# A change to a kernel

A Trainium2 kernel in raw Bass. Each change is traced through the code before it is run; then its result is given, and at the end why.

## The inputs

From the reference program:

~~~python
D_MODEL = 1024
BATCH = 1
SEQ = 256
DEPTH = 2
DEC_BATCH = 1
DEC_SEQ = 64
PAST_LEN = 512
CHUNK = 64
POOL_WINDOWS = (2, 4, 8, 16)
N_POOL_GROUPS = len(POOL_WINDOWS)
POOL_GW = D_MODEL // N_POOL_GROUPS
POOL_BUF = max(POOL_WINDOWS) - 1
WINDOW = 128
N_BACK = WINDOW // CHUNK
HEAD_DIM = 64
N_HEADS = D_MODEL // HEAD_DIM
N_KV_HEADS = 4
GROUP = N_HEADS // N_KV_HEADS
D_FF = 7 * D_MODEL // 2
N_EXPERTS = 8
TOP_K = 2
PLE_DIM = 256
EPS = 1e-6
N_A = DEPTH // 2
N_B = DEPTH - N_A
N_DENSE = (DEPTH + 1) // 2
N_MOE = DEPTH // 2
NEG = -1e30
kernel_name = 'yoco_pool_swa_sink_stream_step'
_drawn_inputs = setup_inputs
def setup_inputs(seed: int = 0) -> dict:
    key = jax.random.key(seed)
    ks = iter(jax.random.split(key, 40))
    f32 = jnp.float32
    def nrm(shape, scale=1.0):
        return jax.random.normal(next(ks), shape, f32) * scale
    kv_buf = _kv_buf_len()
    kvw = N_KV_HEADS * HEAD_DIM
    qw = N_HEADS * HEAD_DIM
    return {
        'x_prompt': nrm((BATCH, SEQ, D_MODEL)),
        'x_sample': nrm((DEC_BATCH, DEC_SEQ, D_MODEL)),
        'state_pool': nrm((N_A, DEC_BATCH, POOL_BUF, D_MODEL)),
        'cache_k': nrm((DEC_BATCH, kv_buf, N_KV_HEADS, HEAD_DIM)),
        'cache_v': nrm((DEC_BATCH, kv_buf, N_KV_HEADS, HEAD_DIM)),
        'p_prompt': nrm((DEPTH, BATCH, SEQ, PLE_DIM)),
        'p_sample': nrm((DEPTH, DEC_BATCH, DEC_SEQ, PLE_DIM)),
        'g_mix': 1.0 + nrm((DEPTH, D_MODEL), 0.05),
        'g_ffn': 1.0 + nrm((DEPTH, D_MODEL), 0.05),
        'g_ple': 1.0 + nrm((DEPTH, D_MODEL), 0.05),
        'g_kv': 1.0 + nrm((D_MODEL,), 0.05),
        'g_final': 1.0 + nrm((D_MODEL,), 0.05),
        'w_pool': nrm((N_A, N_POOL_GROUPS, POOL_GW, POOL_GW), POOL_GW ** -0.5),
        'pool_scale': 1.0 + nrm((N_A, D_MODEL), 0.1),
        'w_q': nrm((N_B, D_MODEL, qw), D_MODEL ** -0.5),
        'b_q': nrm((N_B, qw), 0.02),
        'w_k': nrm((D_MODEL, kvw), D_MODEL ** -0.5),
        'b_k': nrm((kvw,), 0.02),
        'w_v': nrm((D_MODEL, kvw), D_MODEL ** -0.5),
        'b_v': nrm((kvw,), 0.02),
        'w_o': nrm((N_B, qw, D_MODEL), qw ** -0.5),
        'sinks': nrm((N_B, N_HEADS), 0.5),
        'w1_dense': nrm((N_DENSE, D_MODEL, D_FF), D_MODEL ** -0.5),
        'w3_dense': nrm((N_DENSE, D_MODEL, D_FF), D_MODEL ** -0.5),
        'w2_dense': nrm((N_DENSE, D_FF, D_MODEL), D_FF ** -0.5),
        'w_router': nrm((N_MOE, D_MODEL, N_EXPERTS), D_MODEL ** -0.5),
        'b_router': nrm((N_MOE, N_EXPERTS), 0.01),
        'w1_moe': nrm((N_MOE, N_EXPERTS, D_MODEL, D_FF), D_MODEL ** -0.5),
        'w3_moe': nrm((N_MOE, N_EXPERTS, D_MODEL, D_FF), D_MODEL ** -0.5),
        'w2_moe': nrm((N_MOE, N_EXPERTS, D_FF, D_MODEL), D_FF ** -0.5),
        'w_ple_proj': nrm((DEPTH, PLE_DIM, D_MODEL), PLE_DIM ** -0.5),
        'w_ple_gate': nrm((DEPTH, D_MODEL, D_MODEL), D_MODEL ** -0.5),
    }
def setup_inputs(seed=0):
    import zlib
    import numpy as np
    out = dict(_drawn_inputs(seed))
    spreads = {}
    factors = {'g_ple': 2.957, 'b_q': 8.0, 'b_k': 3.053, 'sinks': 34.518, 'b_router': 4.858, 'b_v': 2.674}
    for name, (base, spread) in spreads.items():
        noise = np.random.default_rng([zlib.crc32(name.encode()), seed]).standard_normal(out[name].shape)
        drawn = base * np.exp(spread * noise) if base else spread * noise
        out[name] = __import__('jax').numpy.asarray(drawn.astype(out[name].dtype))
    for name, factor in factors.items():
        out[name] = (out[name] * factor).astype(out[name].dtype)
    return out
~~~

## The kernel

This version passes the check below. Parts that the changes do not touch are left out, as marked.

~~~python
import concourse.bass as bass
from concourse import mybir
from contextlib import ExitStack
F32 = mybir.dt.float32
F32R = mybir.dt.float32r
BF16 = mybir.dt.bfloat16
I32 = mybir.dt.int32
U32 = mybir.dt.uint32
ALU = mybir.AluOpType
ACT = mybir.ActivationFunctionType
AX = mybir.AxisListType
P = 128
D, TP, TS = 1024, 256, 64
T = TP + TS
KC = D // P
# ... lines 16 to 39 left out
SEQ = [("g", 0), ("u", 0)]
# ... lines 41 to 57 left out
def build(nc, A):
    ctx = ExitStack()
    with ctx:
# ... lines 61 to 64 left out
        PS = ctx.enter_context(nc.psum_tensor("PS", [P, 8, 512], F32))
        raw = sb("raw", [P, NRAW, UNIT])
        Sh, Sl = sb("Sh", [P, NSPL, UNIT], F32R), sb("Sl", [P, NSPL, UNIT], F32R)
        NA = 12 * T
        Ah, Al = sb("Ah", [P, NA], F32R), sb("Al", [P, NA], F32R)
# ... lines 70 to 110 left out
        y_dram = nc.dram_tensor("y_dram", (T + P, D), F32, kind="Internal").ap()
        rows_dram = nc.dram_tensor("rows_dram", (T, D), F32, kind="Internal").ap()
        cnt = sb("cnt", [1, 4])
        extra = sb("extra", [1, 1], I32)
        def view(t, a, n, k=None):
            v = t[:, a:a + n]
            return v if k is None else v.rearrange("p (k n) -> p k n", k=k)
        sq3 = view(sq, 0, KC * T, KC)
        Ah3, Al3 = view(Ah, 0, KC * T, KC), view(Al, 0, KC * T, KC)
        PA = (KC * T, 3072)
        xrows, hrows = view(G, 0, 3 * D, 3), view(G, 3 * D, 3 * D, 3)
        gB = view(G, 6 * D, D)
        steady, first = view(G, 7 * D, 4 * BAND, 4), view(G, 7 * D + 4 * BAND, 4 * BAND, 4)
        tail, head = view(G, 7 * D + 8 * BAND, 4 * TS, 4), view(G, 7 * D + 8 * BAND + 4 * TS, 16)
        ssq, std3, rs = view(st, 16, 3), view(st, 19, 3), view(st, 22, 3)
        sg, gmt = view(sq, 0, 2 * T, 2), view(sq, 2 * T, 2 * T, 2)
        rstd2 = rstd[:, None, :].broadcast_to([P, 2, T])
        def operand(a, s, c):
            return view(a, KC * T + T * c, T) if s == 3 and c < 3 else view(a, T * c, T)
        guT = view(G, 0, FC * T, FC)
        GUOFF = [2 * T * n for n in (5, 0, 1, 2, 5, 0, 2, 5)]
        sig, gtm, ep3s = view(G, 0, 2 * T, 2), view(G, 2 * T, 2 * T, 2), (view(G, 4 * T, KC * T, KC), sq3)
        xw, yrows = view(G, 4 * T, KC * T, KC), view(G, 12 * T, 3 * D, 3)
# ... lines 134 to 136 left out
        qT = view(G, 0, KC * T, KC)
        kTt = view(G, KC * T, 2 * NKEY, 2)
        vv = view(G, KC * T + 2 * NKEY, 1024, 4)
        pb0 = KC * T + 2 * NKEY + 1024
        pp = view(G, pb0, 4 * 384, 4)
        psm = view(G, pb0 + 4 * 384, 512, 2)
        vT = view(sq, 0, 2 * T, 2)
        pTr = view(sq, 0, 2048, 4)
        hrow = view(G, pb0, 3 * D, 3)
        xrow = view(G, FC * T - D, D)
        yrow = view(G, pb0 - 640, D)
        yback = view(G, FC * T - 4 * D, 3 * D, 3)
        sgm, gum = view(G, 0, 1024, 2), view(G, 1024, 1024, 2)
        yout = hT[:, :, :].rearrange("p k t -> p (k t)")[:, 0:1024]
        xgh, xgl = view(Ah, 0, KC * P, KC), view(Al, 0, KC * P, KC)
        gth, gtl = view(Ah, 1024, 1024, 8), view(Al, 1024, 1024, 8)
# ... lines 153 to 167 left out
        h_ready, hh_ready, hl_ready = sem("h_ready"), sem("hh_ready"), sem("hl_ready")
# ... lines 169 to 179 left out
        hrow_done, hrow_ready = sem("hrow_done"), sem("hrow_ready")
# ... lines 181 to 183 left out
        P_ready, gath_done, xh_ready, xl_ready, slots_done, gs_ready = (sem(n) for n in (
            "P_ready", "gath_done", "xh_ready", "xl_ready", "slots_done", "gs_ready"))
# ... lines 186 to 280 left out
        def _(pool):
# ... lines 282 to 332 left out
            def gather_rows(count):
                pool.wait_ge(ix_ready, count)
# ... lines 335 to 375 left out
        def _(act):
# ... lines 377 to 380 left out
            def hi(q, r=0):
# ... lines 382 to 384 left out
                for o in (0, UNIT // 2):
                    nc.scalar.activation(Sh[:, q % NSPL, o:o + UNIT // 2], raw[:, q % NRAW, o:o + UNIT // 2], ACT.Copy).then_inc(hi_ready, 1)
# ... lines 387 to 401 left out
            def weighted(g, k, c0, c1):
                out = hT if k == 4 else xw
                for c in range(c0, c1):
                    act.wait_ge(x_ready, KC * (k - 1) + c + 1)
                    nc.scalar.activation(out[:, c, :], xT[:, c, :], ACT.Copy, scale=vec[:, g, c:c + 1]).then_inc(h_ready, 1)
            def high_g(s, g, k, c0=0, c1=KC):
                for c in range(c0, c1):
                    act.wait_ge(x_ready, KC * (k - 1) + (c | (k == 1)) + 1)
                    nc.scalar.activation(operand(Ah, s, c), xT[:, c, :], ACT.Copy, scale=vec[:, g, c:c + 1]).then_inc(hh_ready, 1)
# ... lines 411 to 419 left out
            for c in range(KC):
                act.wait_ge(band_done, c + 1)
                nc.scalar.activation(Ah3[:, c, :], PS[:, c, 0:T], ACT.Copy).then_inc(hh_ready, 1)
# ... lines 423 to 434 left out
            def high_gu(d, src):
                o = GUOFF[d]
                nc.scalar.activation(view(Ah, o, 2 * T), src, ACT.Copy).then_inc(gh_ready, 1)
# ... lines 438 to 465 left out
            nc.scalar.activation(view(Ah, PA[0], 2 * T), pT[:, :], ACT.Copy).then_inc(ph_ready, 1)
            def embedding(layer, q, n):
# ... lines 468 to 472 left out
                nc.scalar.activation(ep3s[layer][:, c, :], PS[:, EBANK[n] if layer else c, 0:T], ACT.Copy).then_inc(eple_ready, 1)
            def gate_phase(layer, k, s, g, q, r, ahead):
# ... lines 475 to 499 left out
                if layer:
# ... lines 501 to 504 left out
                    for t in range(3):
                        r = TS if t == 2 else P
                        act.wait_ge(hrow_done, 7 + t)
                        nc.scalar.activation(yrows[0:r, t, 0:512], PS[0:r, t, :], ACT.Copy, scale=rsc[0:r, t:t + 1]).then_inc(yfirst_ready, 1)
# ... lines 509 to 534 left out
            nc.scalar.activation(view(Ah, PA[1], 2 * T), pT[:, :], ACT.Copy).then_inc(ph_ready, 1)
# ... lines 536 to 554 left out
                nc.scalar.activation(st[:, o + 20:o + 25], st[:, o + 10:o + 15], ACT.Exp).then_inc(exp_done, 1)
            def high_o(j):
                act.wait_ge(pv_done, j + 1)
                nc.scalar.activation(Ah3[:, j, :], PS[:, PVBANK[j % 2], 0:T], ACT.Copy).then_inc(oh_ready, 1)
            table(ACT.Exp)
            query(0)
            query(1)
            query(2)
            exps(0)
            exps(1)
            query(3)
            for j in range(KC):
                if 1 <= j < KC - 1:
                    exps(j + 1)
                for n in range(2):
                    act.wait_ge(pT_done, 2 * j + n + 1)
                    nc.scalar.activation(pTr[:, 2 * (j % 2) + n, :], PS[:, 5 + n, :], ACT.Copy).then_inc(pT_ready, 1)
                if j:
                    high_o(j - 1)
            high_o(KC - 1)
            hi(Q_O + 2)
            table(ACT.Sqrt)
            hi(Q_O + 3)
            def row_copy(t, half):
                r, o = TS if t == 2 else P, 512 * half
                act.wait_ge(hrow_done, 3 * half + t + 1)
                nc.scalar.activation(hrow[0:r, t, o:o + 512], PS[0:r, RBANK[t], :], ACT.Copy).then_inc(hrow_ready, 1)
            for u in range(4):
                for c in (2 * u, 2 * u + 1):
                    squares(4, c, c + 1)
                    weighted(G_FFN1, 4, c, c + 1)
                    if c == 6:
                        for t in range(3):
                            row_copy(t, 0)
                if u < 2:
                    hi(Q_O + u + 4)
            act.wait_ge(part_logits, 1)
            nc.scalar.activation(std[:, :], PS[:, 7, 0:T], ACT.Copy).then_inc(part_moved, 1)
            row_copy(0, 1)
            root_columns(4)
            row_copy(1, 1)
            row_copy(2, 1)
            table(ACT.Exp)
            act.wait_ge(top_ready, 1)
            nc.scalar.activation(rt[:, :, 1], rt[:, :, 0], ACT.Exp).then_inc(gexp_ready, 1)
# ... lines 600 to 606 stand in the diff
            high_x(0, 1)
            high_x(1, 2)
            embedding(1, Q_EMB, KC - 1)
            hi(Q_O + 7)
            act.wait_ge(routed, 1)
            m = act.value_load(extra[0:1, 0:1], min_val=0, max_val=2)
            def turn(at, last):
                def high_t(b):
                    act.wait_ge(t_done, at(NBK) + (b + 1))
                    nc.scalar.activation(view(Ah, 1024 + 512 * (b % 2), 512), PS[:, 0, :], ACT.Copy).then_inc(th_ready, 1)
                for n in range(NU):
                    kind, b = SEQ[n // 2]
                    if n % 2 and kind == "g":
                        if b == 0:
                            act.wait_ge(gs_ready, at(1) + 1)
                        act.wait_ge(unit_done, at(NU) + (Q_MOE + n + 1))
                        nc.scalar.activation(sgm[:, b % 2, :], PS[:, 2 + 2 * (b % 2), :], ACT.Silu, scale=gs[:, 1:2]).then_inc(msilu_done, 1)
                    if n % 2 == 0 and kind == "u" and b:
                        high_t(b - 1)
                    if n == NU - 4:
                        if not last:
                            high_x(0, at(2) + 3)
                            high_x(1, at(2) + 4)
                        high_t(NBK - 1)
                    if n == NU - 1:
                        if not last:
                            act.wait_ge(unit_done, at(NU) + (Q_MOE + NU))
                            act.wait_ge(y_summed, at(16) + 64)
                        for hf in range(2):
                            if last:
                                if hf:
                                    act.wait_ge(unit_done, at(NU) + (Q_MOE + NU))
                                else:
                                    act.wait_ge(yhalf_done, 1)
                                nc.scalar.activation(yout[:, 512 * hf:512 * hf + 512], PS[:, 6 + hf, :], ACT.Copy, scale=gs[:, 0:1]).then_inc(yh_ready, 1)
                            else:
                                nc.scalar.activation(yrow[:, 512 * hf:512 * hf + 512], PS[:, 6 + hf, :], ACT.Copy,
                                                     scale=gs[:, 0:1]).then_inc(y_ready, 1)
                    if not last or n < NU - 1:
                        hi(Q_MOE + n + NSPL, at(RND))
            with act.Fori(0, m * NE + (NE - 1)) as i:
                turn(lambda k: i * k, False)
            turn(lambda k: m * (NE * k) + (NE - 1) * k, True)
            end = m * (NE * RND) + (NE - 1) * RND
            gate_phase(1, 5, 5, G_PLE1, Q_MOE + NU - 1, end, False)
        @block.tensor
        def _(pe):
# ... lines 654 to 723 left out
            def chunk_by_chunk(q, banks, s, left=None):
                w = [tuple(unit(q + n, KC)) for n in range(len(banks))]
                for k in range(KC):
                    pe.wait_ge(hl_ready, KC * s + k + 1)
                    for (wh, wl), bank in zip(w, banks):
                        for f in range(2):
                            last = mm3(PS[:, bank + f, 0:T], wh[:, k, P * f:P * f + P], wl[:, k, P * f:P * f + P], operand(Ah, s, k), operand(Al, s, k),
# ... lines 731 to 763 left out
            def down_unit(d, r=0):
# ... lines 765 to 767 left out
                gh, gl = view(Ah, o, 2 * T, 2), view(Al, o, 2 * T, 2)
# ... lines 769 to 780 left out
            def embed(layer, q, ns):
                wh, wl = unit(q, 2)
                pe.wait_ge(pl_ready, layer + 1)
                pAh, pAl = (view(x, PA[layer], 2 * T, 2) for x in (Ah, Al))
                for n in ns:
# ... lines 786 to 789 left out
                    elif n < 3:
                        pe.wait_ge(h_ready, KC)
# ... lines 792 to 796 left out
                        last = mm3(PS[:, bank, 0:T], wh[:, i, P * c:P * c + P], wl[:, i, P * c:P * c + P], pAh[:, i, :], pAl[:, i, :], i == 0, i == 1)
                    last.then_inc(unit_done if n == KC - 1 else part_done, 1)
            def gate_phase(layer, k, s, q, r):
                order = ORDS[layer]
                if not layer:
                    embed(layer, q, range(KC))
                for u in range(4):
                    wh, wl = unit(q + 1 + u, KC, r)
                    if layer and u == 0:
                        pe.wait_ge(eple_ready, KC * layer + max(order.index(0), order.index(1)) + 1)
                        for kk in range(KC):
                            pe.wait_ge(hl_ready, KC * s + kk + 1)
                            for f in range(2):
                                done = mm3(PS[:, f, 0:T], wh[:, kk, P * f:P * f + P], wl[:, kk, P * f:P * f + P], Ah3[:, kk, :], Al3[:, kk, :],
                                           kk == 0, kk == KC - 1, skip_group_check=True)
                                if f == 0 and kk == KC - 1:
                                    done.then_inc(half_done, 1)
                        done.then_inc(unit_done, 1)
                        continue
                    for f in range(2):
                        c = 2 * u + f
                        if c == 2 + layer:
                            pe.wait_ge(eple_ready, KC * layer + order.index(7) + 1)
                            if layer:
                                norm(k)
                        if c == 7:
                            pe.wait_ge(std_ready, k + 1)
                        pe.wait_ge(eple_ready, KC * layer + order.index(c) + 1)
                        dense(PS[:, c, 0:T], wh, wl, f, Ah3, Al3, (hl_ready, KC * s),
                              k if c == 2 and not layer else None).then_inc(unit_done if f else half_done, 1)
                if layer:
                    def turned(t, c, bank):
                        r = TS if t == 2 else P
                        return nc.tensor.transpose(PS[0:r, bank, P * (c % 4):P * (c % 4) + P], xw[:, c, P * t:P * t + r], ident[:, :])
                    def columns(c, start):
                        for t in range(3):
                            r = TS if t == 2 else P
                            last = mm(PS[0:r, STATB[k + 1], t:t + 1], squared(k + 1)[:, c, P * t:P * t + r], ones[:, 0:1], start and t == 0, not start,
                                      skip_group_check=True)
                        return last
                    pe.wait_ge(h_ready, KC + 4)
                    for t in range(3):
                        for c in range(4):
                            last = turned(t, c, t)
                        last.then_inc(hrow_done, 1)
# ... lines 842 to 854 stand in the diff
            pe.wait_ge(gsc_ready, KC)
            norm(3)
            def scores(j):
                a, b0 = j // 4, 2 * (j % 2)
                def part(b, half, c0, cols, q0, keys):
                    o = 64 * b
                    return mm(PS[64 * half:64 * half + 64, b0 + b, c0:c0 + cols], qT[o:o + 64, j, q0:q0 + 64],
                              kTt[o:o + 64, a, keys:keys + cols], True, True, skip_group_check=True)
                def sample(b, half):
                    o = 64 * b
                    return mm(PS[o:o + 64, b0 + half, 384:480], qT[o:o + 64, j, TP:T],
                              kTt[o:o + 64, a, TP + 96 * half:TP + 96 * half + 96], True, True, skip_group_check=True)
                sample(0, 1)
                sample(1, 0).then_inc(crossed, 1)
                for b in range(2):
                    part(b, b, 64 * b, 192, P + 64 * b, 64 * b)
                for b in range(2):
                    part(b, b, 256, 64 + 64 * b, 64 * b, 0)
                for b in range(2):
                    sample(b, b)
                pe.wait_ge(crossed, j + 1)
                for b in range(2):
                    part(b, 1 - b, 64 - 64 * b, 192, 2 * P - 64 - 64 * b, 64 - 64 * b)
                for b in range(2):
                    last = part(b, 1 - b, 256, P - 64 * b, 64 - 64 * b, 0)
                last.then_inc(score_done, 1)
            for u in range(4):
                if u == 3:
                    pe.wait_ge(cache_loaded, 32)
                    pe.wait_ge(masked, 1)
                    scores(0)
                    pe.wait_ge(masked, 2)
                    scores(1)
                    pe.wait_ge(v_ready, 3)
                if u == 1:
                    pe.wait_ge(std_ready, 4)
                if u >= 2:
                    pe.wait_ge(qs_ready, u - 1)
                wh, wl = unit(Q_Q + u, KC)
                for f in range(2):
                    dense(PS[:, QBANK[u] + f, 0:T], wh, wl, f, Ah3, Al3, (hl_ready, 4 * KC)).then_inc(unit_done if f else half_done, 1)
                if u == 1:
                    pe.wait_ge(vT_ready, 2)
                    for t in range(3):
                        n = TS if t == 2 else P
# ... lines 900 to 958 left out
            def row_blocks(c):
                for t in range(3):
                    r, q = TS if t == 2 else P, c % 4
                    last = nc.tensor.transpose(PS[0:r, RBANK[t], P * q:P * q + P], hT[:, c, P * t:P * t + r], ident[:, :])
                    if q == 3:
                        last.then_inc(hrow_done, 1)
# ... lines 965 to 972 left out
            for u in range(1, 4):
# ... lines 974 to 976 left out
                for f in range(2):
                    dense(PS[:, 2 * (u % 2) + f, 0:T], wh, wl, f, Ah3, Al3, (ol_ready, 0)).then_inc(unit_done if f else half_done, 1)
                    if u == 3 and f == 0:
                        pe.wait_ge(h_ready, 4)
# ... lines 981 to 983 left out
            pe.wait_ge(h_ready, KC - 1)
            for c in (4, 5, 6):
                row_blocks(c)
            pe.wait_ge(small_loaded, 48)
            for k in range(KC - 1):
                logits(k)
            pe.wait_ge(h_ready, KC)
            logits(KC - 1).then_inc(part_logits, 1)
            row_blocks(7)
            norm_columns(4)
            pe.wait_ge(fold_ready, 1)
            pe.wait_ge(part_moved, 1)
            folded()
            embed(1, Q_EMB, range(2))
            pe.wait_ge(sel_ready, 1)
            for t in range(4):
                for i in range(min(t, 2) + 1):
                    w = trib if i == t else onesb
                    last = mm(PS[:, 1, 8 * t:8 * t + 8], w[:, :], sel[:, i, :], i == 0, i == min(t, 2))
            last.then_inc(pos_done, 1)
            def gather(count):
                pe.wait_ge(xrow_loaded, count * 16)
                for hf in range(2):
                    for c in range(4):
                        last = nc.tensor.transpose(PS[:, 1 + 3 * hf, P * c:P * c + P], xrow[:, 512 * hf + P * c:512 * hf + P * c + P], ident[:, :])
                    last.then_inc(gath_done, 1)
            def slot_info():
                for t in range(3):
                    last = mm(PS[:, 1, 0:8], Pm[:, t, :], tg[:, t, :], t == 0, t == 2)
                last.then_inc(slots_done, 1)
            embed(1, Q_EMB, range(2, 3))
            pe.wait_ge(number_ready, 1)
            for t in range(3):
                last = mm(PS[:, 1, 0:2], Pm[:, t, :], tg[:, t, 0:2], t == 0, t == 2)
            last.then_inc(number_done, 1)
            embed(1, Q_EMB, range(3, KC - 1))
            pe.wait_ge(rpart_ready, 4)
            pe.wait_ge(P_ready, 1)
            slot_info()
            pe.wait_ge(eple_ready, KC + 4)
            pe.wait_ge(sn_ready, 1)
            gather(1)
            embed(1, Q_EMB, range(KC - 1, KC))
            pe.wait_ge(routed, 1)
            m = pe.value_load(extra[0:1, 0:1], min_val=0, max_val=2)
            def turn(at, last):
                def up(kind, b, h):
                    n = POS[kind, b] + h
# ... lines 1032 to 1043 stand in the diff
                def transposes(b):
                    pe.wait_ge(gum_ready, at(NBK) + (b + 2))
                    pe.wait_ge(tl_ready, at(NBK) + (b + 1))
                    for q in range(4):
                        done = nc.tensor.transpose(PS[:, 0, P * q:P * q + P], gum[:, b % 2, P * q:P * q + P], ident[:, :])
                    done.then_inc(t_done, 1)
                def down(b, h):
                    if h == 0:
                        pe.wait_ge(tl_ready, at(NBK) + (b + 2))
                    if b == 0 and h == 0:
                        pe.wait_ge(y_ready, at(2) + 2)
                    wh, wl = unit(Q_MOE + POS["d", b] + h, 2, at(RND))
                    if last and b == NBK - 1 and h == 1:
                        for hf in range(2):
                            for f in range(2):
                                j = 4 * (b % 2) + 2 * h + f
                                done = mm3(PS[:, 6 + hf, :], gth[:, j, :], gtl[:, j, :], wh[:, f, 512 * hf:512 * hf + 512], wl[:, f, 512 * hf:512 * hf + 512],
                                           False, f == 1)
                            done.then_inc(unit_done if hf else yhalf_done, 1)
                        return
                    for f in range(2):
                        if POS["d", b] + h == NU - 4 and f == 1:
                            transposes(NBK - 1)
                        for hf in range(2):
                            j = 4 * (b % 2) + 2 * h + f
                            done = mm3(PS[:, 6 + hf, :], gth[:, j, :], gtl[:, j, :], wh[:, f, 512 * hf:512 * hf + 512], wl[:, f, 512 * hf:512 * hf + 512],
                                       b == 0 and h == 0 and f == 0, b == NBK - 1 and h == 1 and f == 1)
                    done.then_inc(unit_done, 1)
                def earlier(c):
                    if c == 0:
                        pe.wait_ge(y_back, 48)
                    else:
                        pe.wait_ge(y_added, c)
                    for t in range(3):
                        r = TS if t == 2 else P
                        done = nc.tensor.transpose(PS[:, 1, P * t:P * t + r], yback[0:r, t, P * c:P * c + P], ident[0:r, 0:r])
                    done.then_inc(yT_done, 1)
                for kind, b in SEQ:
                    if kind == "u" and b:
                        transposes(b - 1)
                    if POS[kind, b] == NU - 4 and not last:
                        gather(at(1) + 2)
                    for h in range(2):
                        n = POS[kind, b] + h
                        if n == NSLOT and not last:
                            pe.wait_ge(P_ready, at(1) + 2)
# ... lines 1090 to 1092 left out
                        if kind == "d":
                            down(b, h)
                        else:
                            up(kind, b, h)
# ... lines 1097 to 1109 left out
        def _(v):
# ... lines 1111 to 1122 left out
            def low(out, x, high, done):
                return nc.vector.tensor_tensor(out, x, high.bitcast(F32), ALU.subtract).then_inc(done, 1)
# ... lines 1125 to 1127 left out
            def low_g(s, g, c):
                v.wait_ge(hh_ready, KC * s + c + 1)
                nc.vector.scalar_tensor_tensor(out=operand(Al, s, c), in0=xT[:, c, :], scalar=vec[:, g, c:c + 1], in1=operand(Ah, s, c).bitcast(F32),
# ... lines 1131 to 1173 left out
            for c in range(KC):
                v.wait_ge(hh_ready, c + 1)
                low(Al3[:, c, :], PS[:, c, 0:T], Ah3[:, c, :], hl_ready)
# ... lines 1177 to 1213 left out
            def six_units(i, at, j0=0):
                for j in range(j0, 6):
                    if j % 2:
                        glu_dense(i, j // 2, at(j // 2))
# ... lines 1218 to 1222 left out
            six_units(0, j0=1, at=lambda b: view(G, 2 * T * b, 2 * T, 2))
            with v.Fori(1, 4) as i:
                six_units(i, lambda b: G[:, bass.ds(i * (6 * T) + 2 * T * b, 2 * T)].rearrange("p (k n) -> p k n", k=2))
            def low_gu(d, src):
                low(view(Al, GUOFF[d], 2 * T), src, view(Ah, GUOFF[d], 2 * T), gl_ready)
# ... lines 1228 to 1239 left out
                for d in range(2, 8):
                    v.wait_ge(gh_ready, i * 6 + (d + 1))
                    low_gu(d, G[:, bass.ds(i * (12 * T) + 2 * T * d, 2 * T)])
                    lo(Q_DOWN + d, i)
            lo(Q_PROJ)
            lo(Q_PROJ + 1)
            v.wait_ge(ph_ready, 1)
            low(view(Al, PA[0], 2 * T), pT[:, :], view(Ah, PA[0], 2 * T), pl_ready)
            for c in range(KC):
                if c < KC - 1:
                    v.wait_ge(part_done, 7 * NUP + c + 1)
                else:
                    v.wait_ge(unit_done, Q_PROJ)
                nc.vector.tensor_tensor(xT[:, c, :], xT[:, c, :], PS[:, (c + 4) % 8, 0:T], ALU.add).then_inc(x_ready, 1)
                if c:
                    low_g(2, G_PLE0, c - 1)
            low_g(2, G_PLE0, KC - 1)
            def gate_phase(layer, k, s, g, q, r, ahead):
                if ahead:
                    lo(q + 2, r)
                tree(k)
                lo(q + 3, r)
                norm(k)
                def gate_normed(c):
                    if c % 2:
                        v.wait_ge(unit_done, r * NRAW + (q + 2 + c // 2))
                    else:
                        v.wait_ge(half_done, 12 * layer + c // 2 + 1)
                    nc.vector.tensor_tensor(sig[:, c % 2, :], PS[:, c, 0:T], rstd[:, :], ALU.mult).then_inc(gsc_ready, 1)
                def gated(d):
                    v.wait_ge(eple_ready, KC * layer + ORDS[layer].index(d) + 1)
                    v.wait_ge(sig_ready, KC * layer + d + 1)
                    link(nc.vector.tensor_tensor(gtm[:, d % 2, :], sig[:, d % 2, :], ep3s[layer][:, d, :], ALU.mult))
                    nc.vector.tensor_tensor(xT[:, d, :], xT[:, d, :], gtm[:, d % 2, :], ALU.add).then_inc(x_ready, 1)
                if layer:
                    gate_normed(0)
                    for c in range(1, 5):
                        gate_normed(c)
                        gated(c - 1)
                    gate_normed(5)
                    gated(4)
                    gated(5)
                    for c in (1, 2, 3):
                        added(k + 1, c)
                    gate_normed(6)
# ... lines 1285 to 1292 stand in the diff
                gate_normed(1)
                gated(0)
                gate_normed(2)
                gated(1)
                lo(q + 4, r)
                gate_normed(3)
                gated(2)
                gate_normed(4)
                gated(3)
                lo(q + 5, r)
                low_g(3, G_KV, 0)
                gate_normed(5)
                gated(4)
                low_g(3, G_KV, 1)
                gated(5)
                lo(q + 6, r)
                low_g(3, G_KV, 2)
                gate_normed(6)
                gated(6)
                gate_normed(7)
                gated(7)
            gate_phase(0, 2, 2, G_PLE0, Q_PROJ, 0, True)
            for c in range(3, KC):
                low_g(3, G_KV, c)
            tree(3)
            lo(Q_GATE + 6)
            for c in range(KC):
                low_g(4, G_MIX1, c)
            norm(3)
            lo(Q_K + 3)
            for a in range(2):
                nc.vector.tensor_tensor(hT[:, 2 * a:2 * a + 2, :], PS[:, 2 * a:2 * a + 2, 0:T], rstd2, ALU.mult).then_inc(kvs_ready, 1)
            def low_p1():
                v.wait_ge(ph_ready, 2)
                low(view(Al, PA[1], 2 * T), pT[:, :], view(Ah, PA[1], 2 * T), pl_ready)
            def query_scaled(u):
                if u >= 2:
                    v.wait_ge(q_ready, 2 * u - 2)
                v.wait_ge(unit_done, Q_Q + u + 1)
                nc.vector.tensor_tensor(hT[:, 4 + 2 * (u % 2):6 + 2 * (u % 2), :], PS[:, QBANK[u]:QBANK[u] + 2, 0:T], rstd2,
                                        ALU.mult).then_inc(qs_ready, 1)
            query_scaled(0)
            lo(Q_V + 3)
            low_p1()
            lo(Q_Q + 3)
# ... lines 1338 to 1371 left out
            def low_o(j):
                v.wait_ge(oh_ready, j + 1)
                low(Al3[:, j, :], PS[:, PVBANK[j % 2], 0:T], Ah3[:, j, :], ol_ready)
# ... lines 1375 to 1390 left out
                    if c % 2:
                        v.wait_ge(unit_done, Q_O + u + 1)
                    else:
                        v.wait_ge(half_done, 9 + u)
                    nc.vector.tensor_tensor(xT[:, c, :], xT[:, c, :], PS[:, c % 4, 0:T], ALU.add).then_inc(x_ready, 1)
                    if c >= 2:
                        added(4, c - 1)
                if u < 2:
                    lo(Q_O + u + 4)
            added(4, KC - 1)
            v.wait_ge(std_ready, 5)
            nc.vector.reciprocal(rsc[:, 0:2], stdc[:, 0:2])
            link(nc.vector.reciprocal(rsc[0:TS, 2:3], stdc[0:TS, 2:3]))
            v.sem_inc(rs_ready, 1)
            v.wait_ge(consts, NCONST + 2)
            v.wait_ge(lg_done, 1)
            for t in range(3):
                r = TS if t == 2 else P
                last = nc.vector.scalar_tensor_tensor(out=lg[0:r, t, :], in0=PS[0:r, 7, NE * t:NE * t + NE], scalar=rsc[0:r, t:t + 1],
                                                      in1=br[0:r, :], op0=ALU.mult, op1=ALU.add)
            link(last)
            for t in range(3):
                last = nc.vector.max(top[:, t, :], lg[:, t, :])
            link(last)
            for t in range(3):
                last = nc.vector.max_index(topi[:, t, :], top[:, t, :], lg[:, t, :])
            link(last)
            nc.vector.tensor_tensor(rt[:, :, 0], top[:, :, 1], top[:, :, 0], ALU.subtract).then_inc(top_ready, 1)
            nc.vector.tensor_copy(rt[:, 0:2, 2:4], topi[:, 0:2, 0:2])
            link(nc.vector.tensor_copy(rt[0:TS, 2, 2:4], topi[0:TS, 2, 0:2]))
            numbers = iota[:, None, 0:NE].broadcast_to([P, 3, NE])
            def column(c):
                return rt[:, :, c:c + 1].broadcast_to([P, 3, NE])
            nc.vector.tensor_tensor(gate[:, :, :], numbers, column(2), ALU.is_equal)
            link(nc.vector.tensor_tensor(oh[:, :, :], numbers, column(3), ALU.is_equal))
            nc.vector.tensor_tensor(sel[:, :, :], gate[:, :, :], oh[:, :, :], ALU.add).then_inc(sel_ready, 1)
            v.wait_ge(pos_done, 1)
            nc.vector.scalar_tensor_tensor(out=posm[:, :, :], in0=PS[:, 1, 0:24].rearrange("p (t e) -> p t e", t=3), scalar=1.0,
                                           in1=sel[:, :, :], op0=ALU.add, op1=ALU.mult).then_inc(stepped, 1)
            most = nc.vector.reduce_max(cnt[0:1, 0:1], PS[0:1, 1, 24:32], AX.X)
            def one_hots(e, steps):
                v.wait_ge(stepped, steps)
                for t in range(3):
                    nc.vector.tensor_scalar(Pm[:, t, :], iota[:, 1:P + 1], posm[:, t, bass.ds(e, 1)], None, ALU.is_equal)
                nc.vector.tensor_copy(tg[:, :, 2:5], gpart[:, :, bass.ds(e, 1), :]).then_inc(P_ready, 1)
# ... lines 1436 to 1443 stand in the diff
                nc.vector.reduce_sum(sn[:, 1:3], PS[:, 1, 2:8].rearrange("p (a b) -> p a b", a=2), AX.X).then_inc(sn_ready, 1)
                v.wait_ge(sn_ready, count)
                nc.vector.tensor_scalar(ix[:, :], sn[:, 0:1], float(T), float(T - 1), ALU.add, ALU.min).then_inc(ix_ready, 1)
            def place_slots(count):
                nc.vector.scalar_tensor_tensor(out=empty[:, :], in0=sn[:, 0:1], scalar=0.0, in1=slot[:, :],
                                               op0=ALU.is_ge, op1=ALU.mult).then_inc(empty_ready, 1)
                v.wait_ge(empty_ready, count)
                nc.vector.scalar_tensor_tensor(out=ixn[:, :], in0=sn[:, 0:1], scalar=float(T), in1=empty[:, :],
                                               op0=ALU.add, op1=ALU.add).then_inc(ixn_ready, 1)
            def use_gates(count):
                nc.vector.tensor_copy(gs[:, :], sn[:, 1:3]).then_inc(gs_ready, 1)
            v.wait_ge(stepped, 1)
            for t in range(3):
                last = nc.vector.tensor_scalar(Pm[:, t, :], iota[:, 1:P + 1], posm[:, t, 0:1], None, ALU.is_equal)
            last.then_inc(number_ready, 1)
            link(most)
            v.wait_ge(number_done, 1)
            nc.vector.reduce_sum(sn[:, 0:1], PS[:, 1, 0:2], AX.X).then_inc(number_taken, 1)
            v.wait_ge(number_taken, 1)
            nc.vector.tensor_scalar(ix[:, :], sn[:, 0:1], float(T), float(T - 1), ALU.add, ALU.min).then_inc(ix_ready, 1)
            v.wait_ge(gexp_ready, 1)
            link(nc.vector.tensor_scalar(rt[:, :, 0], rt[:, :, 1], 1.0, None, ALU.add))
            link(nc.vector.reciprocal(rt[:, :, 0], rt[:, :, 0]))
            link(nc.vector.tensor_tensor(rt[:, :, 0], rt[:, :, 0], rsc[:, :], ALU.mult))
            link(nc.vector.tensor_tensor(rt[:, :, 1], rt[:, :, 1], rt[:, :, 0], ALU.mult))
            nc.vector.tensor_tensor(gate[:, :, :], gate[:, :, :], column(0), ALU.mult)
            link(nc.vector.tensor_tensor(oh[:, :, :], oh[:, :, :], column(1), ALU.mult))
            nc.vector.tensor_tensor(gate[:, :, :], gate[:, :, :], oh[:, :, :], ALU.add).then_inc(gate_ready, 1)
            nc.vector.tensor_scalar(cnt[0:1, 1:2], cnt[0:1, 0:1], float(P), None, ALU.is_gt)
            link(nc.vector.tensor_scalar(cnt[0:1, 2:3], cnt[0:1, 0:1], float(2 * P), None, ALU.is_gt))
            link(nc.vector.tensor_tensor(cnt[0:1, 3:4], cnt[0:1, 1:2], cnt[0:1, 2:3], ALU.add))
            nc.vector.tensor_copy(extra[0:1, 0:1], cnt[0:1, 3:4]).then_inc(routed, 1)
            v.wait_ge(gpart_ready, 4)
            nc.vector.tensor_copy(tg[:, :, 2:5], gpart[:, :, 0:1, :]).then_inc(P_ready, 1)
            v.wait_ge(P_ready, 1)
            nc.vector.tensor_scalar(posm[:, :, 0:1], posm[:, :, 0:1], float(-P), None, ALU.add).then_inc(stepped, 1)
            v.wait_ge(slots_done, 1)
# ... lines 1481 to 1490 stand in the diff
            def turn(at, last, following=None):
                def low_t(b):
                    v.wait_ge(th_ready, at(NBK) + (b + 1))
                    o = 1024 + 512 * (b % 2)
                    low(view(Al, o, 512), PS[:, 0, :], view(Ah, o, 512), tl_ready)
                for n in range(NU):
                    kind, b = SEQ[n // 2]
                    if n % 2 and kind == "u":
                        v.wait_ge(msilu_done, at(NBK) + (b + 1))
                        v.wait_ge(unit_done, at(NU) + (Q_MOE + n + 1))
                        nc.vector.tensor_tensor(gum[:, b % 2, :], sgm[:, b % 2, :], PS[:, 3 + 2 * (b % 2), :], ALU.mult).then_inc(gum_ready, 1)
                    if n % 2 == 0 and kind == "u" and b:
                        low_t(b - 1)
                    if last:
                        if n == 0:
                            nc.vector.tensor_scalar(PT[:, :], iota[:, :], -float(T), sn[:, 0:1], ALU.add, ALU.is_equal).then_inc(PT_ready, 1)
                        if n % 2 == 0 and 0 <= n - NBACK < 2 * KC:
                            c = (n - NBACK) // 2
                            v.wait_ge(yT_done, c + 1)
                            nc.vector.tensor_tensor(xT[:, c, :], xT[:, c, :], PS[:, 1, 0:T], ALU.add).then_inc(y_added, 1)
                    else:
                        if n == NU // 2:
                            one_hots(following, at(1) + 2)
                        if n == NSLOT - 1:
                            v.wait_ge(ixn_ready, at(1) + 1)
                            v.wait_ge(y_summed, at(16) + 64)
                            nc.vector.tensor_copy(ixs[:, :], ixn[:, :]).then_inc(ixs_ready, 1)
                        if n == NSLOT + 1:
                            take_slots(at(1) + 2)
                        if n == NSLOT + 2:
                            place_slots(at(1) + 2)
                    if n == NU - 4:
                        if not last:
                            low_x(0, at(2) + 3)
                            low_x(1, at(2) + 4)
                        low_t(NBK - 1)
                    if n == NU - 1 and not last:
                        v.wait_ge(y_ready, at(2) + 4)
                        use_gates(at(1) + 2)
                    if not last or n < NU - 1:
                        lo(Q_MOE + n + NSPL, at(RND))
            with v.Fori(0, m * NE + (NE - 1)) as i:
                turn(lambda k: i * k, False, (i + 1) % NE)
            turn(lambda k: m * (NE * k) + (NE - 1) * k, True)
            for c in range(KC):
# ... lines 1536 to 1547 left out
            for t in range(3):
                r = TS if t == 2 else P
                v.wait_ge(hrow_done, 10 + t)
                nc.vector.tensor_scalar(yrows[0:r, t, 512:D], PS[0:r, 3 + t, :], rsc[0:r, t:t + 1], None, ALU.mult).then_inc(ysecond_ready, 1)
def kernel(**inputs):
# ... lines 1553 to 1579 left out
    for n in range(NU):
        kind, b = SEQ[n // 2]
        h = n % 2
        if kind == "d":
            o = 512 * b + 256 * h
            moe[:, n] = rows(a["w2_moe"][0][:, o:o + 256].reshape(NE * 256, D), NE)
        else:
            w = a["w1_moe" if kind == "g" else "w3_moe"][0][:, 512 * h:512 * h + 512, 512 * b:512 * b + 512]
# ... lines 1588 to 1611 left out
    for name, x in ins.items():
        arrays["in_" + name] = np.ascontiguousarray(x)
        A[name] = nc.dram_tensor("in_" + name, x.shape, mybir.dt.from_np(x.dtype), kind="ExternalInput").ap()
    for name, shape in outs.items():
        A[name] = nc.dram_tensor("out_" + name, shape, F32, kind="ExternalOutput").ap()
# ... lines 1617 to 1625 left out
~~~

## The check

Each version is built for the chip and then run in the instruction-level simulator with its race detector on. The run must end, and the outputs must be finite and agree with the reference within bounds. A version can fail by a data race, a semaphore race, a deadlock, NaN or inf, wrong values, a read of memory that it has not written, or a refusal by the build. The simulator fills memory that was never written with NaN and refuses most reads of bytes that still belong to an earlier tile.

## Change 1, to the kernel above

~~~diff
--- before.py
+++ after.py
@@ -600,7 +600,8 @@
             table(ACT.Silu)
             def high_x(hf, count):
                 act.wait_ge(gath_done, count)
-                nc.scalar.activation(view(Ah, 512 * hf, 512), PS[:, 1 + 3 * hf, :], ACT.Copy).then_inc(xh_ready, 1)
+                for o in (0, 256):
+                    nc.scalar.activation(view(Ah, 512 * hf + o, 256), PS[:, 1 + 3 * hf, o:o + 256], ACT.Copy).then_inc(xh_ready, 1)
             hi(Q_O + 6)
             for n in range(KC - 1):
                 embedding(1, Q_EMB, n)
@@ -842,13 +843,15 @@
                     pe.wait_ge(gsc_ready, KC * 2 - 1)
                     pe.wait_ge(sum_ready, k + 1)
                     columns(0, True)
+                    pe.wait_ge(h_ready, KC + 7)
+                    for t in range(3):
+                        for c in range(4, 7):
+                            turned(t, c, 3 + t)
                     pe.wait_ge(sq_ready, KC * (k + 2))
                     columns(KC - 1, False).then_inc(stat_done, 1)
                     pe.wait_ge(h_ready, KC + 8)
                     for t in range(3):
-                        for c in range(4, KC):
-                            last = turned(t, c, 3 + t)
-                        last.then_inc(hrow_done, 1)
+                        turned(t, KC - 1, 3 + t).then_inc(hrow_done, 1)
             gate_phase(0, 2, 2, Q_PROJ, 0)
             pe.wait_ge(gsc_ready, 4)
             chunk_by_chunk(Q_K, (0, 2), 3, kv_left)
@@ -1032,12 +1035,12 @@
                     bank = 2 + 2 * (b % 2) + (kind == "u")
                     if kind == "u" and b == 0:
                         pe.wait_ge(eple_ready, 2 * KC)
-                    if kind == "g" and b == 0:
-                        pe.wait_ge(xl_ready, at(2) + (h + 1))
                     if kind == "g" and b != 1 and h == 0:
                         pe.wait_ge(gum_ready, at(NBK) + (b + 1 if b == 0 else b))
                     wh, wl = unit(Q_MOE + n, 4, at(RND))
                     for k in range(4):
+                        if kind == "g" and b == 0 and k % 2 == 0:
+                            pe.wait_ge(xl_ready, at(4) + (2 * h + k // 2 + 1))
                         done = mm3(PS[:, bank, :], xgh[:, 4 * h + k, :], xgl[:, 4 * h + k, :], wh[:, k, :], wl[:, k, :],
                                    h == 0 and k == 0, h == 1 and k == 3)
                     done.then_inc(unit_done, 1)
@@ -1285,8 +1288,8 @@
                     added(k + 1, 4)
                     gated(6)
                     added(k + 1, 5)
+                    gate_normed(7)
                     added(k + 1, 6)
-                    gate_normed(7)
                     gated(7)
                     return
                 gate_normed(0)
@@ -1436,8 +1439,9 @@
                 v.wait_ge(P_ready, steps)
                 nc.vector.tensor_scalar(posm[:, :, bass.ds(e, 1)], posm[:, :, bass.ds(e, 1)], float(-P), None, ALU.add).then_inc(stepped, 1)
             def low_x(hf, count):
-                v.wait_ge(xh_ready, count)
-                low(view(Al, 512 * hf, 512), PS[:, 1 + 3 * hf, :], view(Ah, 512 * hf, 512), xl_ready)
+                for o in (0, 256):
+                    v.wait_ge(xh_ready, 2 * count - 1 + o // 256)
+                    low(view(Al, 512 * hf + o, 256), PS[:, 1 + 3 * hf, o:o + 256], view(Ah, 512 * hf + o, 256), xl_ready)
             def take_slots(count):
                 v.wait_ge(slots_done, count)
                 nc.vector.reduce_sum(sn[:, 0:1], PS[:, 1, 0:2], AX.X)
@@ -1481,10 +1485,10 @@
             nc.vector.reduce_sum(sn[:, 1:3], PS[:, 1, 2:8].rearrange("p (a b) -> p a b", a=2), AX.X).then_inc(sn_ready, 1)
             v.wait_ge(sn_ready, 1)
             lo(Q_O + 6)
+            low_x(0, 1)
+            low_x(1, 2)
             place_slots(1)
             use_gates(1)
-            low_x(0, 1)
-            low_x(1, 2)
             lo(Q_O + 7)
             v.wait_ge(routed, 1)
             m = v.value_load(extra[0:1, 0:1], min_val=0, max_val=2)
~~~

### Trace

1. The diff, hunk by hunk.
 - Scalar `high_x`: one 512-column copy becomes two 256-column copies, each adding 1 to `xh_ready`. Touches `Ah` 0..1023 and PSUM banks 1 and 4.
 - Tensor end of layer-1 `gate_phase`: transposes of chunks 4 to 6 into banks 3, 4, 5 move ahead of the last `columns`, behind a new wait `h_ready >= KC + 7`. Chunk 7 follows alone.
 - Tensor `up`: one `xl_ready` wait per half becomes one per two chunks, with multiplier `at(4)`.
 - Vector layer-1 `gate_phase`: `gate_normed(7)` moves before `added(k + 1, 6)`.
 - Vector `low_x`: two halves, waits on `xh_ready`, two increments of `xl_ready`.
 - Vector before the expert loop: `low_x(0, 1)`, `low_x(1, 2)` move before `place_slots(1)` and `use_gates(1)`.

2. `xh_ready` counts. Scalar calls are `high_x(0, 1)`, `high_x(1, 2)`, then in turn i `high_x(0, 2i+3)`, `high_x(1, 2i+4)`, where the argument is awaited on `gath_done`. `gather` adds one per hf, so `gath_done` keeps its scale. Each call now adds 2 to `xh_ready`. Vector `low_x` waits `2 * count - 1 + o // 256`. For count 1 that is 1, 2; count 2 gives 3, 4; in turn 0 count 3 gives 5, 6 and count 4 gives 7, 8. In turn 6 (NE - 1 = 7 turns when m = 0), counts 15 and 16 give 29..32. Each value matches the n-th copy.

3. The register form: `count` in the loop is `at(2) + 3` = `i * 2 + 3`, an expression. `2 * count - 1 + o // 256` multiplies an expression by a constant on the left. The code has `i * (6 * T) + 2 * T * b` and `m * (NE * k) + (NE - 1) * k`; `(i + 1) % NE` also exists. Does `2 * expr` with the integer on the left work? Printed code only shows the expression on the left; the Bass notes say bass expressions lower to register operations. Subtraction of a constant is likewise ordinary arithmetic. In `gather`, the passing code has `count * 16` with `at(1) + 2` for count, a product of a sum. No printed line refuses the reflected form, and no line proves it; a small risk remains.

4. `xl_ready` in `up`: `at(4) + (2h + k // 2 + 1)`. Turn 0: h = 0 waits 1 and 2 at k = 0, 2; h = 1 waits 3 and 4. Vector supplies 4 before the loop. Turn 1 waits 5..8, supplied during turn 0. The last turn's `at(4)` is `m * (NE * 4) + (NE - 1) * 4`; for m = 0 that is 28, waits 29..32, supplied by turns 0..6 as 4 + 28 = 32. Chunk coverage: `xgh` is `view(Ah, 0, KC * P, KC)`, chunk c at 128c. Piece 1 covers columns 0..255, chunks 0 and 1; h = 0, k = 0, 1 reads those. h = 1, k = 2 reads chunks 6, 7, columns 768..1023, piece 4. Right.

5. Are the waits themselves still enough for the high halves? `xl_ready` follows Vector's read of each `Ah` piece after `xh_ready`, so the high part is complete too. The wait sits inside the accumulation loop, before `mm3`; a wait between accumulating matmuls does not alter flags. Moving it after `unit(...)` reorders only waits: is there a cycle? For turn 0, `unit(Q_MOE + 0, ...)` needs splits of that unit, issued by `lo` calls earlier in Vector order. Both waits had to be met before the first matmul in either order, so a wait order within one engine is harmless there. For h = 0, k = 2 the first matmul is issued earlier, which is progress only.

6. Early start of `up` on bank 2 at k = 0: with half the low data ready, does the matmul now overlap something once ordered by the full wait? Bank 2 for b = 0, kind "g". In the first turn, earlier users of bank 2 are the embeddings of layer 1 read by `eple_ready`, with banks in `EBANK`, left out. The `eple_ready, 2 * KC` wait is only on "u", b = 0. Old h = 0 waited `xl_ready >= 1`, after `high_x(0, 1)`, which on Scalar follows embeddings n = 0..6. New h = 0, k = 0 waits xl 1, after the first copy of the same `high_x(0)`, also after those seven. The last embedding follows `high_x(1)` in both. So the order relative to Scalar's reads is unchanged. In later turns the "g" wait on `gum_ready` covers bank reuse and is kept.

7. Other orderings carried by the old single waits: `gather` for the next turn writes banks 1 and 4. Bank 1 is also rewritten by `slot_info`, `earlier` and the next gather, after Scalar's and Vector's reads. Pe reaches these after `up` for h = 1, which waited `xl_ready >= at(2)+2` formerly, `at(4)+4` now; both mean all pieces read. Bank 4 (b odd "g") is written by `up("g", 1)`: guarded by "u",0 or later, after all four pieces in program order if "g",0 precedes it, which `SEQ` begins with. Closed.

8. Bank collision in the split: piece 1's Vector read of bank 1, columns 0..255, may now run while Scalar's second copy reads bank 1, columns 256..511. The Trainium skill on PSUM says two engines reading one bank and quadrant at once raise `PSUM_COLLISION`, reads against reads included, even at disjoint columns. Trace it: Scalar issues copy a then copy b back to back; copy a adds to `xh_ready`; Vector waits 1 and starts low a reading `PS[:, 1, 0:256]`. Nothing on Vector waits for copy b before low a, and nothing on Scalar waits for low a before copy b. Formerly Vector waited for the whole 512-column copy, and Scalar next read bank 4. Does the passing code ever do such a thing? `chunk` copies elsewhere use whole banks, e.g. `Ah3[:, c, :]` from `PS[:, c, 0:T]`, followed by a read of that bank after its increment. The yrows copies, `PS[0:r, t, :]`, and `tensor_scalar`, `PS[0:r, 3 + t, :]`, use different banks. `stepped` and `most` are both on Vector, though `P_ready` work reads bank 1 alone.

9. Can the overlap really happen? In the prologue Vector may be late: `lo(Q_O + 6)` precedes `low_x(0, 1)`, and Scalar needs `gath_done` 1. Scalar's copies follow the seven embeddings and `gather(1)` waits `sn_ready`, issued just before `lo(Q_O + 6)`. In the loop, `low_x(0, at(2) + 3)` sits at n = NU - 4, right beside Scalar's `high_x`; Vector waiting for `xh_ready` is a natural state, and then low a starts while copy b runs. So the pair is unordered on any reading, and a detector that works by order reports it whatever the timing.

10. Remaining hunks. The transposes: bank 3..5 writes formerly waited `h_ready >= KC + 8`, now `KC + 7`, one per `weighted` chunk, so chunks 4..6 are final. Banks 3, 4, 5 held gate outputs, read by `gate_normed(3..5)`; `pe.wait_ge(gsc_ready, KC * 2 - 1)` means seven of layer 1's, so 0..6 are read. Bank 7, read by `gate_normed(7)`, is not touched unless `STATB[k + 1]`, left out, names it; `columns(0, True)` behind the same unchanged wait is old. Increments of `hrow_done` stay three, in t order 10, 11, 12, each on the last transpose of its bank. Scalar's yrows copies use banks 0..2.

11. `gate_normed(7)` earlier: it writes `sig[:, 1, :]`, last used by the multiply in `gated(5)`, which Vector has already waited for through `link`. Its wait is on the tensor unit u = 3, which needs no `added(6)` count: its printed waits are `eple_ready`, `std_ready` and the `hl_ready` passed to `dense`. Legal. `place_slots` later: `ixn_ready` is raised later, with no printed wait by `low_x` upon it; `low_x` needs `xh_ready`, which needs `gather(1)`, which needs `sn_ready` 1 and `ix_ready`, both before. No cycle.

12. Weighing: counts, semaphores and data coverage agree everywhere. The one fault is step 8: Scalar's second `high_x` copy and Vector's first `low_x` subtraction read the same bank in the same quadrants with no order between them. The forecast is a PSUM bank conflict, counted with data races, provided the checker counts two reads, as the skill page says the chip does.

Verdict before the run: it fails with a data race (chance of passing: 23 in 100).

### Result

The version failed with a data race.

~~~text
PsumBankConflict: PSUM bank conflict (core 0): DVE READ(PS) and the earlier Activation READ(PS) both use PSUM bank 1, partitions 0-31, and nothing orders them: the earlier instruction is Activation instruction #372 and engine DVE is only synchronized with Activation instructions through #371.
Prior Instruction I-1886 : ACT Activation out=[dt.float32r@s_Ah_set+256:[[3840, 128], [1, 256]]] in=[dt.float32@PS_set+768:[[4096, 128], [1, 256]], 0, 1, 0] func=ActivationFunctionType.Copy  update:S[xh_ready]++1
Current Instruction I-8312 : DVE TensorTensor wait:S[xh_ready]>=1 out=[dt.float32r@s_Al_set:[[3840, 128], [1, 256]]] in=[dt.float32@PS_set+512:[[4096, 128], [1, 256]], dt.float32@s_Ah_set:[[3840, 128], [1, 256]]] op=AluOpType.subtract  update:S[xl_ready]++1
~~~

## Trying a fix

Step 8 found this fault. The message's prior I-1886 is the Scalar copy of columns 256..511 of bank 1 (`PS_set+768`); I-8312 is Vector's first subtraction (`PS_set+512`), released by `xh_ready` >= 1, which covers Activation only through #371, not #372. Vector must wait for both copies of a half.

~~~diff
--- before.py
+++ after.py
@@ -1441,5 +1441,5 @@
             def low_x(hf, count):
                 for o in (0, 256):
-                    v.wait_ge(xh_ready, 2 * count - 1 + o // 256)
+                    v.wait_ge(xh_ready, 2 * count)
                     low(view(Al, 512 * hf + o, 256), PS[:, 1 + 3 * hf, o:o + 256], view(Ah, 512 * hf + o, 256), xl_ready)
             def take_slots(count):
~~~

Call n of `high_x` ends at `xh_ready` 2n, so both subtractions now start after both copies of their bank, and Scalar moves on to the other bank. The prologue waits 2 and 4, turn 0 waits 6 and 8. `xl_ready` still gains four per pair, so the finer waits in `up` stay right. No cycle appears, since Scalar's second copy needs nothing from Vector. The remaining risk is the moved transposes: the left-out `STATB` entry could name bank 3, 4 or 5. Chance of passing: 88 in 100.

The patched version passed the check.

The run confirms that raising Vector's wait to the whole pair ends the conflict (the patched version was not run on a chip). It cures the fault: bank 1's second Scalar read now precedes both Vector reads. It gives up Vector's overlap with that copy, so the Scalar split and its extra increment no longer release anything early; the halved `low_x` and the finer `xl_ready` waits stay. The forecast's `STATB` risk was a guess at a left-out line. The other hunks passed only together.

## Why change 1 failed

The rule that decides the case is in the Trainium skill on PSUM: two engines must not access one bank and 32-partition quadrant at once, and reads against reads at disjoint columns count. Before the change one 512-column copy raised `xh_ready` once, so Vector's read of a bank came after Scalar's whole read of it. A chip would be harmed when the reads overlap: the page measures `PSUM_COLLISION` and wrong data.

The trace in hindsight. The forecast before the first run was right. Step 8 decided it, and step 9 showed that no timing is needed for the pair to be unordered.

Two remarks inside step 8 are false. "chunk copies elsewhere use whole banks": its example reads `PS[:, c, 0:T]`, 320 of 512 columns. "`P_ready` work reads bank 1 alone": the `tg` copies that raise `P_ready` read `gpart`, not PSUM.

Step 3's doubt is settled as to legality: the message comes from a built program, so the reflected product was accepted. The counts of steps 2 and 4 stand in the patched version, where Vector awaits the last count of each pair from step 2.

Step 6 rested on `EBANK`, step 10 on `STATB` and step 5 on `unit`, all left out. The patched version keeps those parts of the change and passed. Step 8's remark that the yrows copies and `tensor_scalar` use different banks is not needed for the verdict.

To carry over. When a copy out of one PSUM bank is split so that a second engine can start after the first piece, check whether the first engine's remaining pieces still touch that bank and quadrant; disjoint columns, even of reads, do not make it safe.
